# A change to a kernel

A Trainium2 kernel in raw Bass. Each change is traced through the code before it is run; then its result is given, and at the end why.

## The inputs

From the reference program:

~~~python
D_MODEL = 1024
BATCH = 1
SEQ = 512
DEPTH = 1
CHUNK = 64
Q_BLOCK = 128
A_HEADS = 8
A_HEAD_DIM = 64
A_WIDTH = A_HEADS * A_HEAD_DIM
B_HEADS = 8
B_Q_RANK = 256
B_KV_RANK = 128
B_NOPE = 64
B_ROPE = 32
B_V_DIM = 64
B_WIDTH = B_HEADS * B_V_DIM
ROPE_BASE = 10000.0
FFN_HIDDEN = 2816
NORM_EPS = 1e-6
NEG_INF = -1e30
IN_SIZES = (A_WIDTH, A_WIDTH, A_WIDTH, A_HEADS, B_Q_RANK, B_KV_RANK, B_ROPE, D_MODEL, D_MODEL)
IN_WIDTH = 3 * A_WIDTH + A_HEADS + B_Q_RANK + B_KV_RANK + B_ROPE + 2 * D_MODEL
NSA_HEADS = 16
NSA_KV_GROUPS = 2
NSA_HEADS_PER_GROUP = NSA_HEADS // NSA_KV_GROUPS
NSA_HEAD_DIM = 64
CMP_BLOCK = 32
CMP_STRIDE = 16
CMP_HIDDEN = 256
SLC_BLOCK = 64
SLC_TOPN = 16
WINDOW = 512
ROPE_THETA = 500000.0
ROPE_DIM = NSA_HEAD_DIM // 4
FORCED_SCORE = 1.0e4
RET_HEADS = 8
RET_KEY_DIM = 64
RET_VAL_DIM = 128
RET_CHUNK = 128
RET_ROPE_THETA = 10000.0
D_FF = 2816
EPS = 1e-6
GN_EPS = 1e-5
NEG_INF_2 = -1e30
NSA_Q_W = NSA_HEADS * NSA_HEAD_DIM
D_IN = sum(IN_WIDTHS)
def setup_inputs(seed=0):
    out = dict(first_inputs(seed))
    for name, value in second_inputs(seed + 1).items():
        if name != "x":
            out[name + "_2"] = value
    return out
def setup_inputs(seed=0):
    import zlib
    import numpy as np
    out = dict(_drawn_inputs(seed))
    spreads = {}
    factors = {'q_a_norm_g': 8.0,
     'kv_a_norm_g': 6.924,
     'b_gate': 8.0,
     'ffn1_norm_2': 5.867,
     'mix_norm_2': 4.389,
     'cmp_pos_emb_2': 52.201,
     'ret_gn_gain_2': 23.613,
     'ffn2_norm_2': 20.52,
     'final_norm_2': 22.416}
    for name, (base, spread) in spreads.items():
        noise = np.random.default_rng([zlib.crc32(name.encode()), seed]).standard_normal(out[name].shape)
        drawn = base * np.exp(spread * noise) if base else spread * noise
        out[name] = __import__('jax').numpy.asarray(drawn.astype(out[name].dtype))
    for name, factor in factors.items():
        out[name] = (out[name] * factor).astype(out[name].dtype)
    return out
~~~

## The kernel

This version passes the check below. Parts that the changes do not touch are left out, as marked.

~~~python
from contextlib import ExitStack
import numpy as np
import concourse.bass as bass
from concourse import mybir
P = 128
D = 1024
S = 512
KT = D // P
TB = S // P
FF = 2816
FT = FF // P
RING = 4
# ... lines 13 to 43 left out
COLS = {}
# ... lines 45 to 52 left out
def build_program(nc, stream, xt, cols, tables, rows, decays, pos, w2, out):
    top = ExitStack()
    with top:
# ... lines 56 to 70 left out
        ident = sb("ident", [P, P], F32, 88 * K)
        ones = sb("ones", [P, P], F32, 88 * K + 512)
        col = sb("col", [P, P], F32, 89 * K)
# ... lines 74 to 76 left out
        norm_r = sb("norm_r", [P, S], F32, 96 * K)
# ... lines 78 to 99 left out
        banks = [top.enter_context(nc.psum_tensor(f"bank{b}", [P, S], F32)) for b in range(8)]
# ... lines 101 to 113 left out
        def high_part(act, ring, slot, at=slice(0, CW)):
# ... lines 115 to 117 left out
        def low_part(dve, ring, slot, at=slice(0, CW)):
# ... lines 119 to 133 left out
        def mm3(to, a_hi, a_lo, b_hi, b_lo, start=True, stop=True):
            nc.tensor.matmul(to, a_hi, b_hi, start=start, stop=False, skip_group_check=True)
            nc.tensor.matmul(to, a_hi, b_lo, start=False, stop=False, skip_group_check=True)
            return nc.tensor.matmul(to, a_lo, b_hi, start=False, stop=stop, skip_group_check=True)
        def mm2(to, both, first, second, start=True, stop=True):
            nc.tensor.matmul(to, both, first, start=start, stop=False, skip_group_check=True)
            return nc.tensor.matmul(to, both, second, start=False, stop=stop, skip_group_check=True)
        def tile_chunk(slot, to, b_hi, b_lo, at=0, tiles=KT, normed=None):
# ... lines 142 to 148 left out
        norm_sems = {k: sem(f"norm_{k}") for k in ("squared", "summed", "root", "recip", "scaled", "hi", "lo", "low", "added")}
# ... lines 150 to 155 left out
        def scaled_parts(gain):
# ... lines 157 to 165 left out
            def dve_part(dve):
                for k in range(KT):
                    if k >= 4:
                        dve.wait_ge(m["lo"], b["lo"] + k - 3)
                    nc.vector.scalar_tensor_tensor(squares[:, k % 4, :], x[:, k, :], col[:, gain + k:gain + k + 1],
                                                   norm_r[:], ALU.mult, ALU.mult).then_inc(m["scaled"], 1)
# ... lines 172 to 176 left out
                    nc.gpsimd.tensor_tensor(xn_lo[:, k, :], squares[:, k % 4, :], xn_hi[:, k, :],
                                            ALU.subtract).then_inc(m["lo"], 1)
            return act_part, dve_part, pool_part, (m["hi"], b["hi"]), (m["lo"], b["lo"])
        gains_made = sem("gains_made")
        def joint_gains(dve):
            fin, ffn = (col[:, COLS[n]:COLS[n] + KT] for n in ("fin1", "ffn1"))
            weights = col[:, COLS["weights"]:COLS["weights"] + KT]
            nc.vector.tensor_tensor(col[:, COLS["gains"]:COLS["gains"] + KT], fin, ffn, ALU.mult).then_inc(gains_made, 1)
            nc.vector.tensor_tensor(weights, fin, fin, ALU.mult).then_inc(gains_made, 1)
            dve.wait_ge(gains_made, 2)
            nc.vector.tensor_scalar(weights, weights, EPS, None, ALU.add).then_inc(gains_made, 1)
        def joint_root(act):
            act.wait_ge(gains_made, 3)
            weights = col[:, COLS["weights"]:COLS["weights"] + KT]
            nc.scalar.activation(weights, weights, ACT.Sqrt).then_inc(gains_made, 1)
        ffn_sems = {k: sem(f"ffn_{k}") for k in ("scaled", "silu", "product", "hi", "lo", "x", "done")}
        fin_sems = {k: sem(f"fin_{k}") for k in ("square", "added", "summed", "root", "scaled")}
        fin_out = sem("fin_out")
        fin_r = sb("fin_r", [P, S], F32, A0 + 96 * K)
        joint_sq = sb("joint_sq", [P, S], F32, A0 + 42 * K)
        xg_hi = sb("xg_hi", [P, KT, S], F32R, A0 + 16 * K)
# ... lines 198 to 203 stand in the diff
        C1, C3, C2, C4 = range(4)
        S2, S1, S3, S4 = range(4)
        S_AT = ((0, 0), (1, 1), (1, 0), (0, 1))
        S_ORDER = (S1, S2, S4, S3)
        SUM_OF = {S1: 1, S3: 2, S2: 3, S4: 4}
        XZY = ((0, 1, 2), (4, 5, 6))
        assert BODIES == KT
        s_first = sb("s_first", [P, 2, 2, HT * P], F32, A0 + 20 * K)
        s_holes = [sb(f"s_holes{g}", [P, HT, S], F32, (56 + 16 * g) * K) for g in range(2)]
        sp_parts = []
        def next_chunk(sp, n, pairs=0):
            sp.wait_ge(split_lo, 2 * pairs + (n - 1))
            sp.dma_start(w_raw[:, n % 2, :], stream[2 * pairs + n]).then_inc(loaded[n % 2], 16)
        def feed_forward(name, factor, gain, source_done, banks_free, joint=None, closing=None, opened=None):
            first_in, first_down = FIRST[f"{name}_in"], FIRST[f"{name}_down"]
            s, m, f = ffn_sems, norm_sems, fin_sems
            nb = count_up(squared=KT, summed=1, root=1, recip=1, hi=KT, low=KT, added=KT - 1, lo=2)
            first_one, b = ffns[0] == 0, FT * ffns[0]
            x_before, done_before = KT * ffns[0], (KT - 1) * ffns[0]
            ffns[0] += 1
            N_IN, N_DOWN = 4, 4
# ... lines 225 to 270 left out
            lb = count_up(squared=KT, added=KT - 3, summed=1, root=1, recip=1) if closing or opened else None
            ob = count_up(hi=KT, low=KT) if opened else None
            last_bank = banks[2] if opened else banks[0]
            def pe_part(pe):
                slots = []
                for j in range(2):
# ... lines 277 to 280 left out
                    for k in range(KT):
                        pe.wait_ge(m["hi"], nb["hi"] + max(k + 1, banks_free))
                        w = slice(k * P, (k + 1) * P)
                        nc.tensor.matmul(banks[j][:], w_hi[:, slots[j], w], xn_hi[:, k, :], start=k == 0, stop=False,
                                         skip_group_check=True)
                        nc.tensor.matmul(banks[j][:], w_lo[:, slots[j], w], xn_hi[:, k, :], start=False, stop=False,
                                         skip_group_check=True)
                for j in range(2):
                    for k in range(KT):
                        pe.wait_ge(m["low"], nb["low"] + k + 1)
                        last = nc.tensor.matmul(banks[j][:], w_hi[:, slots[j], k * P:(k + 1) * P], xn_lo[:, k, :],
                                                start=False, stop=k == KT - 1, skip_group_check=True)
# ... lines 293 to 297 left out
                for k in range(KT):
                    if k == KT - 2:
                        pe.wait_ge(m["added"], nb["added"] + KT - 1)
                        nc.tensor.matmul(banks[7][:], ones[:], total_sq, start=True, stop=True,
                                         skip_group_check=True).then_inc(m["summed"], 1)
# ... lines 303 to 347 left out
                def down(j, k, start, stop, i=0, n=0):
                    pe.wait_ge(s["lo"], k + (b + 3))
                    slot = ready(pe, first_down, j, i, n)
                    for o in (range(KT) if stop else DOWN_ORDER):
                        if start and o in (0, 4):
                            pe.wait_ge(s["product"], b + FT + 1 + o // 4)
                        if joint and start and o == 7:
                            pe.wait_ge(f["root"], 1)
# ... lines 356 to 361 left out
                if joint:
                    pe.wait_ge(f["added"], KT)
                    nc.tensor.matmul(banks[7][:], ones[:], fin_r[:], start=True, stop=True).then_inc(f["summed"], 1)
# ... lines 365 to 369 left out
                if not lb:
# ... lines 371 to 376 left out
                    slots[j] = ready(pe, first_down, j)
                for o in range(KT):
                    w = slice(o * P, (o + 1) * P)
                    for j in (FT - 2, FT - 1):
                        end = mm3(banks[o][:], w_hi[:, slots[j], w], w_lo[:, slots[j], w], down_hi[:, j % 4, :],
                                  down_lo[:, j % 4, :], False, j == FT - 1)
                        if o == KT - 1:
                            end.then_inc(used, 1)
                    if o < KT - 1:
                        end.then_inc(s["done"], 1)
                if closing:
                    last_scale(pe)
            last_root, last_recip = small[:, 4:4 + TB], small[:, 8:8 + TB]
            def last_scale(pe):
                pe.wait_ge(s["x"], x_before + 1)
                pe.wait_ge(m["added"], lb["added"] + KT - 2)
                pe.wait_ge(m["squared"], lb["squared"] + KT)
                for tb in range(TB):
                    at = slice(tb * P, (tb + 1) * P)
                    nc.tensor.matmul(banks[0][:, tb:tb + 1], total_sq[:, at], ones[:, 0:1], start=True, stop=False,
                                     skip_group_check=True)
# ... lines 398 to 409 stand in the diff
                nc.tensor.matmul(last_bank[:], ones[:], total_sq, start=True, stop=False, skip_group_check=True)
                for k in (KT - 2, KT - 1):
                    pe.wait_ge(m["squared"], lb["squared"] + k + 1)
                    end = nc.tensor.matmul(last_bank[:], ones[:], squares[:, k % 4, :], start=False, stop=k == KT - 1,
                                           skip_group_check=True)
                end.then_inc(m["summed"], 1)
            def act_part(act):
                if joint:
                    act.wait_ge(gains_made, 4)
                for k in range(KT):
                    act.wait_ge(source_done[0], source_done[1] + k)
                    nc.scalar.activation(xn_hi[:, k, :], x[:, k, :], ACT.Identity,
                                         scale=col[:, gain + k:gain + k + 1]).then_inc(m["hi"], 1)
                ahead(high_part, act, first_in, 0)
                for k in range(KT):
                    if k == 2:
                        ahead(high_part, act, first_in, 1)
                    if k >= 4:
                        act.wait_ge(m["added"], nb["added"] + max(k - 4, 1))
                    weight = COLS["weights"] + k
                    nc.scalar.activation(squares[:, k % 4, :], x[:, k, :], ACT.Square,
                                         scale=col[:, weight:weight + 1] if joint else 1.0).then_inc(m["squared"], 1)
                ahead(high_part, act, first_in, 2)
                ahead(high_part, act, first_in, 3)
                for k in range(KT):
                    nc.scalar.activation(scaled_x[:, k, :], x[:, k, :], ACT.Identity,
                                         scale=col[:, gain + k:gain + k + 1]).then_inc(c["gate"], 1)
                act.wait_ge(m["summed"], nb["summed"] + 1)
                nc.scalar.activation(norm_r[:], banks[7][:], ACT.Sqrt,
                                     bias=col[:, COLS["eps2" if joint else "eps"]:COLS["eps2" if joint else "eps"] + 1],
                                     scale=1.0 / D).then_inc(m["root"], 1)
# ... lines 441 to 457 left out
                def snap(n, bank):
                    nc.scalar.activation(snaps[:, n], banks[bank][:, 0:H], ACT.Copy).then_inc(c["gate"], 1)
# ... lines 460 to 490 left out
                for t in range(PLAIN):
# ... lines 492 to 502 left out
                    if joint and t == PLAIN - 1:
                        nc.scalar.activation(fin_r[:], x[:, 0, :], ACT.Square).then_inc(f["added"], 1)
# ... lines 505 to 511 left out
                if joint:
                    act.wait_ge(f["summed"], 1)
                    nc.scalar.activation(fin_r[:], banks[7][:], ACT.Sqrt, bias=col[:, COLS["eps"]:COLS["eps"] + 1],
                                         scale=1.0 / D).then_inc(f["root"], 1)
                with act.Fori(0, FT // 4) as i:
                    for j in range(4):
                        ahead(high_part, act, first_down, j, i, N_DOWN)
                        down_high(j + 2, i * 4 + (j + 2))
                last_of_stream(act, high_part)
                if lb:
                    eps = col[:, COLS["eps"]:COLS["eps"] + 1]
                    nc.scalar.activation(small[:, 0:1], eps, ACT.Sqrt)
                    for k in range(KT):
                        act.wait_ge(s["x"], x_before + k + 1)
                        if k >= 4:
                            act.wait_ge(m["added"], lb["added"] + max(k - 4, 1))
                        nc.scalar.activation(squares[:, k % 4, :], x[:, k, :], ACT.Square).then_inc(m["squared"], 1)
                        if opened:
                            nc.scalar.activation(xg_hi[:, k, :], x[:, k, :], ACT.Identity,
                                                 scale=col[:, opened + k:opened + k + 1]).then_inc(m["hi"], 1)
                    if opened:
                        ahead(high_part, act, FIRST["b2_cmp"], 0)
# ... lines 534 to 539 stand in the diff
                        ahead(part, eng, first_down, j, i, N_DOWN)
            def last_of_stream(eng, part):
                for j in range(FT // 4 * 4, FT):
                    ahead(part, eng, first_down, j)
            def dve_part(dve):
                if first_one:
                    dve.sem_inc(s["product"], 2)
                for k in range(KT):
                    dve.wait_ge(m["hi"], nb["hi"] + k + 1)
                    nc.vector.scalar_tensor_tensor(xn_lo[:, k, :], x[:, k, :], col[:, gain + k:gain + k + 1],
                                                   xn_hi[:, k, :], ALU.mult, ALU.subtract).then_inc(m["low"], 1)
                for j in range(4):
                    ahead(low_part, dve, first_in, j)
                dve.wait_ge(m["root"], nb["root"] + 1)
                nc.vector.reciprocal(norm_r[:], norm_r[:]).then_inc(m["recip"], 1)
                dve.wait_ge(m["recip"], nb["recip"] + 1)
                def normed(to, bank, count):
                    nc.vector.tensor_tensor(to, banks[bank][:], norm_r[:], ALU.mult).then_inc(s["scaled"], 1)
                def gated(to, t, scaled, silus):
                    dve.wait_ge(s["scaled"], scaled)
                    dve.wait_ge(s["silu"], silus)
# ... lines 561 to 568 left out
                def joined(to, bank, n):
                    nc.vector.tensor_tensor(to, banks[bank][:, 0:H], snaps[:, n], ALU.add).then_inc(c["gated"], 1)
                def seven(i, q, more):
# ... lines 572 to 589 left out
                    nc.vector.tensor_tensor(silu[q][:], silu[q][:], norm_r[:], ALU.mult).then_inc(s["scaled"], 1)
                    nc.vector.tensor_tensor(h_tile(i, q, 1), h_tile(i, q, 1), norm_r[:, H:S], ALU.mult)
# ... lines 592 to 594 left out
                    nc.vector.tensor_tensor(h_tile(i, q, 0), banks[x_bank][:, 0:H], norm_r[:, 0:H], ALU.mult
                                            ).then_inc(s["scaled"], 1)
                    gated(h_tile(i, q), q, 4 * i + (2 * (b + PLAIN + q) + 2), 2 * i + (b + PLAIN + q + 1))
                    if joint and q == 1 and more:
                        dve.wait_ge(f["square"], i + 1)
                        dve.wait_ge(f["added"], i + 1)
                        nc.vector.tensor_tensor(fin_r[:], banks[3][:], fin_r[:], ALU.add).then_inc(f["added"], 1)
# ... lines 602 to 631 left out
                if joint:
                    dve.wait_ge(f["root"], 1)
                    nc.vector.reciprocal(fin_r[:], fin_r[:]).then_inc(f["root"], 1)
                    dve.wait_ge(f["root"], 2)
                    for k in range(KT):
                        at = joint + k
                        nc.vector.scalar_tensor_tensor(x[:, k, :], x[:, k, :], col[:, at:at + 1], fin_r[:], ALU.mult,
# ... lines 639 to 641 left out
                for k in range(KT):
                    if k < KT - 1:
                        dve.wait_ge(s["done"], done_before + k + 1)
                    else:
                        finished(dve, first_down, FT - 1)
                    nc.vector.scalar_tensor_tensor(x[:, k, :], banks[k][:], factor, x[:, k, :],
                                                   ALU.mult, ALU.add).then_inc(s["x"], 1)
                    if lb and 2 <= k < KT - 1:
                        squares_to(dve, k - 1)
                if opened:
                    for k in range(KT):
                        dve.wait_ge(m["hi"], ob["hi"] + k + 1)
                        nc.vector.scalar_tensor_tensor(xg_lo[:, k, :], x[:, k, :], col[:, opened + k:opened + k + 1],
                                                       xg_hi[:, k, :], ALU.mult, ALU.subtract).then_inc(m["low"], 1)
                    ahead(low_part, dve, FIRST["b2_cmp"], 0)
                if opened:
                    dve.wait_ge(m["root"], lb["root"] + 1)
                    nc.vector.reciprocal(norm_r[:], norm_r[:]).then_inc(m["recip"], 1)
                    dve.wait_ge(m["recip"], lb["recip"] + 1)
                if closing:
                    squares_to(dve, KT - 2)
# ... lines 663 to 673 stand in the diff
                dve.wait_ge(m["squared"], lb["squared"] + k + 1)
                if k > 1:
                    dve.wait_ge(m["added"], lb["added"] + k - 1)
                nc.vector.tensor_tensor(total_sq, squares[:, 0, :] if k == 1 else total_sq, squares[:, k % 4, :],
                                        ALU.add).then_inc(m["added"], 1)
            def pool_part(pool):
                if first_one:
                    pool.sem_inc(s["lo"], 2)
                pool.wait_ge(m["low"], nb["low"] + KT)
                for k in range(1, KT):
                    pool.wait_ge(m["squared"], nb["squared"] + k + 1)
                    if k > 1:
                        pool.wait_ge(m["added"], nb["added"] + k - 1)
                    nc.gpsimd.tensor_tensor(total_sq, squares[:, 0, :] if k == 1 else total_sq, squares[:, k % 4, :],
                                            ALU.add).then_inc(m["added"], 1)
                def sums(i, q):
                    pool.wait_ge(raw_in[q], 32 * i + (raw_loaded + 32))
                    a11, a12, a21, a22 = (raw_of(n, i, q) for n in (S2, S4, S3, S1))
                    nc.gpsimd.tensor_tensor(a22, a21, a22, ALU.add).then_inc(c["sum"], 1)
                    nc.gpsimd.tensor_tensor(a21, a11, a21, ALU.subtract).then_inc(c["sum"], 1)
                    pool.wait_ge(c["sum"], summed(i, q, 2))
# ... lines 695 to 701 left out
                pool.wait_ge(m["added"], nb["added"] + KT - 1)
                nc.gpsimd.tensor_tensor(t1, b12, b11, ALU.subtract).then_inc(c["sum"], 1)
                nc.gpsimd.tensor_tensor(t3, b22, b12, ALU.subtract).then_inc(c["sum"], 1)
                pool.wait_ge(c["sum"], c0["sum"] + 2)
                nc.gpsimd.tensor_tensor(t2, b22, t1, ALU.subtract).then_inc(c["sum"], 1)
                pool.wait_ge(c["sum"], c0["sum"] + 3)
                nc.gpsimd.tensor_tensor(t4, b21, t2, ALU.subtract).then_inc(c["sum"], 1)
                pool.wait_ge(c["sum"], c0["sum"] + 4)
                for i in range(2):
                    for q in range(2):
                        sums(i, q)
                with pool.Fori(2, BODIES) as i:
                    for q in range(2):
                        sums(i, q)
                def down_low(j, k):
                    pool.wait_ge(s["hi"], k + (b + 1))
                    nc.gpsimd.tensor_tensor(down_lo[:, j % 4, :], h[:, bass.ds(k * S, S)], down_hi[:, j % 4, :],
                                            ALU.subtract).then_inc(s["lo"], 1)
                for j in range(2):
                    down_low(j, j)
                finished(pool, first_in, 2 * FT - 1)
# ... lines 723 to 728 stand in the diff
                if odd:
                    next_chunk(sp, first_chunk)
                with sp.Fori((first_chunk + odd) // 2, at // 2) as i:
                    for n in range(2):
                        next_chunk(sp, n, i)
                if at % 2:
                    next_chunk(sp, at - 1)
                sp.wait_ge(m["added"], nb["added"] + KT - 1)
                raw_to(sp, 0, 0)
                for n in range(2):
                    next_chunk(sp, at + n)
                sp.wait_ge(c["sum"], c0["sum"] + 4)
                raw_to(sp, 0, 1)
                for n in range(2, 4):
                    next_chunk(sp, at + n)
                sp.wait_ge(c["lo"], part_made("lo", 0, 0, 4))
                raw_to(sp, 1, 0)
                with sp.Fori(1, BODIES - 1) as i:
                    for n in range(2):
                        next_chunk(sp, at + n, 2 * i)
                    sp.wait_ge(c["lo"], part_made("lo", i - 1, 1, 4))
# ... lines 750 to 763 left out
            recip_done = (m["recip"], lb["recip"] + 1) if lb else None
# ... lines 765 to 833 left out
        def attention(q_raw, k_raw, v_raw, y_tile, scale, latent, fg):
# ... lines 835 to 841 left out
            def score(pe, h):
# ... lines 843 to 846 left out
                for place_of, qb in enumerate(SCORE_ORDER):
# ... lines 848 to 851 left out
                    else:
                        mm2(score_bank(qb), q_both[:, at], k_own[h % 2][:, 0:n], k_mixed[:, 0:n], True, False)
                        last = nc.tensor.matmul(score_bank(qb)[:, qb * P:n], ident_r[:], tri_r[:], start=False,
                                                stop=True, skip_group_check=True)
                    last.then_inc(s["scored"], 1)
            def units_pe(pe, turns_free=None):
                def turn(h, kb):
                    at_least(pe, s["lo"], 4 * h + kb - 1, z["lo"])
                    for qb in range(kb, TB):
                        if kb == 0:
                            pe.wait_ge(s["scaled"], 4 * h + qb + 1 + z["scaled"])
                        last = nc.tensor.transpose(banks[4 + kb % 2][:, (qb - kb) * P:(qb - kb + 1) * P],
                                                   prob[:, h % 2, OFF[qb] + kb * P:OFF[qb] + (kb + 1) * P], ident[:])
# ... lines 865 to 936 left out
            def exps(act, h, blocks):
                act.wait_ge(s["negated"], h + 1 + z["negated"])
                for qb in blocks:
                    at = prob[:, h % 2, scores_rows(qb)]
                    n = 4 * (h % 2) + qb
                    nc.scalar.activation(at, at, ACT.Exp, bias=neg_top[:, n:n + 1], scale=scale,
# ... lines 943 to 977 left out
            def biased(dve, h):
# ... lines 979 to 990 left out
                nc.vector.tensor_scalar(neg_top[:, n:n + 4], top_s[:, n:n + 4], -scale, None,
# ... lines 992 to 1000 left out
                    nc.vector.tensor_scalar(at, at, inverse[:, n:n + 1], None, ALU.mult).then_inc(s["scaled"], 1)
            def units_dve(dve, between):
                for h in range(HEADS1):
# ... lines 1004 to 1021 left out
                    nc.vector.tensor_tensor(gate_out[:, h % 2, :], banks[3][:], norm_r[:], ALU.mult).then_inc(s["cleared"], 1)
# ... lines 1023 to 1036 left out
        def mixer1():
# ... lines 1038 to 1040 left out
            nb = count_up(squared=KT, summed=1, root=1, recip=1, hi=KT, low=KT, added=KT - 1)
            total_sq = hid[:]
            b = count_up(squared=3, summed=2, root=2, recip=2, scaled=3, hi=3, lo=3)
# ... lines 1044 to 1056 left out
            def pe_part(pe):
                pair_by_parts(pe, fq, (banks[0], banks[1]), xn_hi, xn_lo, (m["hi"], nb["hi"]), (m["low"], nb["low"]))
                for j in range(2, 8):
# ... lines 1060 to 1062 left out
                    for k in range(KT):
                        if j == 3 and k == KT // 2:
                            pe.wait_ge(m["added"], nb["added"] + KT - 1)
                            nc.tensor.matmul(banks[7][:], ones[:], total_sq, start=True, stop=True,
                                             skip_group_check=True).then_inc(m["summed"], 1)
# ... lines 1068 to 1077 left out
                pe.wait_ge(m["recip"], nb["recip"] + 1)
                for tb in range(TB):
                    last = nc.tensor.transpose(banks[7][:, tb:tb + 1], norm_r[0:1, tb * P:(tb + 1) * P], ident[0:1, 0:1])
# ... lines 1081 to 1084 left out
                def cumulated():
                    for tb in range(TB):
                        for n, part in enumerate((lft_hi, lft_lo)):
                            last = nc.tensor.matmul(banks[3][0:8, tb * P:S], part[:, 8 * tb:8 * tb + 8], cumul[:, 0:S - tb * P],
                                                    start=tb == 0 and n == 0, stop=tb == TB - 1 and n == 1,
                                                    skip_group_check=True)
                    last.then_inc(a["lft_t"], 1)
                pe.wait_ge(a["token"], 2)
                for j in range(4):
                    slot = ready(pe, fv, j)
                    for t in range(2):
                        if j == 2 and t == 1:
# ... lines 1097 to 1099 left out
                            for k in range(3):
                                last = nc.tensor.matmul(banks[1 + k // 2][:], ones[:], c_sq[:, k, :], start=k != 1, stop=k != 0)
                                if k:
                                    last.then_inc(m["summed"], 1)
                        if j == 3 and t == 0:
                            pe.wait_ge(m["root"], b["root"] + 2)
# ... lines 1106 to 1109 left out
                        for tb in range(TB):
                            at = slice(tb * P, (tb + 1) * P)
                            last = mm3(banks[4 + tb][:], xn_hi[:, k, at], xn_lo[:, k, at], w_hi[:, slot, w],
                                       w_lo[:, slot, w], k == 0, k == KT - 1)
                    last.then_inc(used, 1)
                    if j == 1:
                        pe.wait_ge(a["c"], 3)
                        pe.wait_ge(a["f_dve"], 4)
                        for tb in range(TB):
                            last = nc.tensor.transpose(banks[3][:, 8 * tb:8 * tb + 8],
                                                       forget[0:8, 0, tb * P:(tb + 1) * P], ident[0:8, 0:8])
# ... lines 1121 to 1124 left out
                for j in range(4):
# ... lines 1126 to 1149 left out
                    if j == 2:
                        for tb in range(TB):
                            pe.wait_ge(a["mk"], tb + 1)
                            at = slice(tb * P, (tb + 1) * P)
                            last = mm3(banks[4 + tb][:], c_hi[:, 2, at], c_lo[:, 2, at], w_hi[:, slot, 0:S],
                                       w_lo[:, slot, 0:S])
                            last.then_inc(a["ready"] if tb < 3 else used, 1)
# ... lines 1157 to 1163 left out
            def act_part(act):
                for k in range(KT):
# ... lines 1166 to 1169 left out
                    nc.scalar.activation(xn_hi[:, k, :], x[:, k, :], ACT.Identity,
                                         scale=col[:, COLS["mix1"] + k:COLS["mix1"] + k + 1]).then_inc(m["hi"], 1)
# ... lines 1172 to 1180 left out
                nc.scalar.activation(norm_r[:], banks[7][:], ACT.Sqrt, bias=col[:, COLS["eps"]:COLS["eps"] + 1],
                                     scale=1.0 / D).then_inc(m["root"], 1)
# ... lines 1183 to 1193 left out
                nc.scalar.activation(forget[0:8, 3, :], forget[0:8, 2, :], ACT.Ln,
                                     bias=col[0:8, COLS["one"]:COLS["one"] + 1]).then_inc(a["f_act"], 1)
# ... lines 1196 to 1210 left out
                for n, width in enumerate((256, 128)):
                    act.wait_ge(m["summed"], b["summed"] + n + 1)
                    nc.scalar.activation(c_r[:, n, :], banks[1 + n][:], ACT.Sqrt, bias=col[:, COLS["eps"]:COLS["eps"] + 1],
                                         scale=1.0 / width).then_inc(m["root"], 1)
# ... lines 1215 to 1257 left out
            def dve_part(dve):
# ... lines 1259 to 1264 left out
                for k in range(KT):
# ... lines 1266 to 1269 left out
                    nc.vector.scalar_tensor_tensor(xn_lo[:, k, :], x[:, k, :], col[:, gain:gain + 1], xn_hi[:, k, :],
# ... lines 1271 to 1274 left out
                dve.wait_ge(m["root"], nb["root"] + 1)
                nc.vector.reciprocal(norm_r[:], norm_r[:]).then_inc(m["recip"], 1)
                dve.wait_ge(m["recip"], nb["recip"] + 1)
                dve.wait_ge(consts_in, 80)
                for j in range(8):
# ... lines 1280 to 1282 left out
                    nc.vector.tensor_tensor(qk_raw[:, j, :], banks[j % 7][:], norm_r[:], ALU.mult).then_inc(a["qk"], 1)
                    if j == 2:
                        dve.wait_ge(a["pos"], 16)
                        step(nc.vector.tensor_copy(rope_s[r, :], rope_i[r, :]))
                        step(nc.vector.tensor_scalar(rope_s[r, :], rope_s[r, :], col[r, COLS["freq"]:COLS["freq"] + 1], None,
# ... lines 1288 to 1296 left out
                for j in range(3):
                    ahead(low_part, dve, fc, j)
                    finished(dve, fc, j)
                    nc.vector.tensor_tensor(y1[:, 4 + j, :], banks[1 + j][:], norm_r[:], ALU.mult).then_inc(a["c"], 1)
# ... lines 1301 to 1309 left out
                nc.vector.tensor_tensor(forget[0:8, 0, :], banks[0][0:8, :], norm_r[0:8, :], ALU.mult
                                        ).then_inc(a["f_dve"], 1)
                nc.vector.tensor_tensor(y1[64:P, 7, :], banks[0][64:P, :], norm_r[64:P, :], ALU.mult).then_inc(a["fk"], 1)
                dve.wait_ge(a["f_dve"], 1)
                nc.vector.tensor_scalar(forget[0:8, 0, :], forget[0:8, 0, :], col[0:8, COLS["bf"]:COLS["bf"] + 1], None,
# ... lines 1315 to 1324 left out
                step(nc.vector.tensor_scalar(rope_s[r, :], rope_s[r, :], col[r, COLS["sgn"]:COLS["sgn"] + 1], None,
# ... lines 1326 to 1339 left out
                for tb in range(TB):
                    nc.vector.tensor_scalar(v_raw[:, tb, :], banks[4 + tb][:], r_token[:, tb:tb + 1], None, ALU.mult
                                            ).then_inc(a["v"], 1)
                a_scaled(dve, 0)
                def between_a(dve, h):
                    if h == 0:
                        dve.wait_ge(a["cum"], 16)
                    if h in (1, 2):
                        dve.wait_ge(m["root"], b["root"] + h)
                        nc.vector.reciprocal(c_r[:, h - 1, :], c_r[:, h - 1, :]).then_inc(m["recip"], 1)
                    if h == 3:
                        dve.wait_ge(m["recip"], b["recip"] + 2)
                        for k in range(3):
                            nc.vector.scalar_tensor_tensor(y1[:, 4 + k, :], y1[:, 4 + k, :], col[:, C_GAINS[k]:C_GAINS[k] + 1],
# ... lines 1354 to 1364 left out
                for tb in range(TB):
                    made(dve, 2, tb, 4, 10)
                    nc.vector.tensor_copy(mv[:, tb, :], banks[4 + tb][:]).then_inc(a["mv"], 1)
# ... lines 1368 to 1375 left out
            def pool_part(pool):
# ... lines 1377 to 1390 left out
                nc.gpsimd.tensor_copy(ident_r[:], ident[:]).then_inc(s["mask"], 1)
# ... lines 1392 to 1470 left out
        def merge_one():
# ... lines 1472 to 1505 left out
            def act_part(act):
# ... lines 1507 to 1512 left out
                for T in range(KT):
                    ahead(high_part, act, fm, T)
                    act.wait_ge(gates_in[(0, 1, 0, 0, 1, 1, 0, 0)[T]], (16, 16, 32, 32, 32, 32, 48, 48)[T])
                    for g in range(2):
                        at = COLS["bgate"] + g * KT + T
                        nc.scalar.activation(m1_temp(T, g), m1_temp(T, g), ACT.Sigmoid, bias=col[:, at:at + 1]
# ... lines 1519 to 1629 left out
        def mixer2(n_mix2, x_done, last_sum, recip_done, opened):
# ... lines 1631 to 1649 left out
            def cmp_pe(pe):
                slots = []
                for j in range(2):
                    slots.append(ready(pe, fc, j))
                    for k in range(KT):
# ... lines 1655 to 1657 left out
                        nc.tensor.matmul(banks[j][:], w_hi[:, slots[j], w], xg_hi[:, k, :], start=k == 0, stop=False,
                                         skip_group_check=True)
                        nc.tensor.matmul(banks[j][:], w_lo[:, slots[j], w], xg_hi[:, k, :], start=False, stop=False,
                                         skip_group_check=True)
                    if j == 0:
                        last_sum(pe)
                for j in range(2):
                    for k in range(KT):
                        if j == 0:
                            pe.wait_ge(norm_sems["low"], opened["low"] + k + 1)
                        last = nc.tensor.matmul(banks[j][:], w_hi[:, slots[j], k * P:(k + 1) * P], xg_lo[:, k, :],
                                                start=False, stop=k == KT - 1, skip_group_check=True)
# ... lines 1670 to 1678 left out
            def cmp_dve(dve):
                dve.wait_ge(*recip_done)
                for kv in range(2):
                    finished(dve, fc, kv)
                    nc.vector.tensor_tensor(ck[:, 2 * kv, :], banks[kv][:], norm_r[:], ALU.mult).then_inc(ck_copied, 1)
# ... lines 1684 to 1693 left out
            def block_sums(kv):
                for g in range(2):
                    for half in range(2):
                        r = slice(64 * half, 64 * half + 64)
                        view = ck[r, 2 * kv + (g != half), :].rearrange("p (n k two) -> p two k n", k=8, two=2)[:, half]
                        for a in range(2):
                            at = COLS["pos"] + 8 * a
                            emb = col[r, at:at + 8].rearrange("p (k o) -> p k o", o=1).to_broadcast([64, 8, 31])
                            yield blk[r, kv, 8 * a:8 * a + 8, 32 * g:32 * g + 31], view[:, :, a:a + 31], emb
            def pe_part(pe):
                for j in range(2):
                    slot = ready(pe, fv, j)
                    for n in range(4):
                        k, w = 4 * j + n, slice(n * 256, (n + 1) * 256)
                        pe.wait_ge(n_lo[0], n_lo[1] + k + 1)
                        for tb in range(TB):
                            at = slice(tb * P, (tb + 1) * P)
                            last = mm3(banks[4 + tb][:, 0:256], xn_hi[:, k, at], xn_lo[:, k, at], w_hi[:, slot, w],
# ... lines 1712 to 1715 left out
                def folded(kv):
                    pe.wait_ge(t["hid"], kv + 1)
                    for half in range(2):
                        last = nc.tensor.matmul(banks[6 + kv][:, 64 * half:64 * half + 64],
                                                pre[:, kv, half * P:(half + 1) * P], fold, start=True, stop=True,
                                                skip_group_check=True)
                    last.then_inc(t["pre"], 1)
                def compressed_k():
                    pe.wait_ge(t["gelu"], 2)
                    for half in range(2):
                        last = nc.tensor.matmul(banks[6][:, 128:192], w2_sb[:, half, :], hidden_k[:, half, :],
                                                start=half == 0, stop=half == 1, skip_group_check=True)
                    last.then_inc(t["kv"], 1)
                def compressed_v():
                    pe.wait_ge(t["gelu"], 4)
                    pe.wait_ge(t["kc"], 4)
                    for g in range(2):
                        for half in range(2):
                            last = nc.tensor.matmul(banks[6][:, 192 + g * P:192 + (g + 1) * P], hidden_v[:, half, g, :],
                                                    w2_sb[:, 2 + half, :], start=half == 0, stop=half == 1,
                                                    skip_group_check=True)
# ... lines 1737 to 1745 left out
                for c in range(8):
                    kv, part = c // 4, c % 4
                    kq_chunk(c)
                    if c == 0:
                        pe.wait_ge(t["gate"], 1)
                        pe.wait_ge(t["v"], 4)
                        for tb in range(TB):
                            last = nc.tensor.transpose(banks[6][:, 48 * tb:48 * tb + 48], gate_fm[0:48, tb * P:(tb + 1) * P],
                                                       ident[0:48, 0:48])
# ... lines 1755 to 1763 left out
                    for n in range(4):
                        k, w = 4 * part + n, slice(n * 256, (n + 1) * 256)
                        both = blk_parts[:, kv, k].rearrange("p t n -> p (t n)")
                        nc.tensor.matmul(banks[4 + kv][:, 0:256], both, w_hi[:, slot, w], start=k == 0, stop=False,
                                         skip_group_check=True)
                        last = nc.tensor.matmul(banks[4 + kv][:, 0:256], both, w_lo[:, slot, w], start=False,
                                                stop=k == 15, skip_group_check=True)
# ... lines 1771 to 1824 left out
            def dve_part(dve):
# ... lines 1826 to 1833 left out
                for tb in range(TB):
                    nc.vector.tensor_copy(nv[:, tb, :], banks[4 + tb][:, 0:256]).then_inc(t["v"], 1)
                ahead(low_part, dve, fg, 0)
                dve.wait_ge(t["tables"], 128)
                nc.vector.tensor_tensor(fold, ident[:, 0:64], ident[:, 64:P], ALU.add)
                for n in range(10):
# ... lines 1840 to 1852 left out
                    bank = bank_of(n)
                    nc.vector.stream_shuffle(swapped[:, n % 2, :], bank[:], SWAP8).then_inc(q["swapped"], 1)
                    if n >= 2:
                        nc.vector.tensor_tensor(nqk[:, n - 2, :], bank[:], nsa_c[:], ALU.mult).then_inc(q["out"], 1)
                    else:
                        for g in range(2):
                            r = slice(64 * g, 64 * g + 64)
                            last = nc.vector.tensor_tensor(nqk[r, 2 * n + 8 + g, :], bank[r, :], nsa_c[r, :], ALU.mult)
# ... lines 1861 to 1923 left out
        def sparse_attention(start):
# ... lines 1925 to 1968 left out
            def pe_part(pe):
                pe.wait_ge(s["zero"], 1)
                def turn(U, kb):
                    at_least(pe, s["lo"], 4 * U + kb - 1, z["lo"])
                    for qb in range(kb, TB):
                        if kb == 0:
                            pe.wait_ge(s["scaled"], 4 * U + qb + 1 + z["scaled"])
                        last = nc.tensor.transpose(banks[4 + kb % 2][:, (qb - kb) * P:(qb - kb + 1) * P],
                                                   nprob[:, U % 2, OFF[qb] + kb * P:OFF[qb] + (kb + 1) * P], ident[:])
# ... lines 1978 to 1984 left out
                def compressed_turn(i, j):
# ... lines 1986 to 1988 left out
                    for qb in range(TB):
                        last = nc.tensor.transpose(banks[7][:, qb * P:(qb + 1) * P],
                                                   cpad[:, j, qb * P:(qb + 1) * P], ident[:])
# ... lines 1992 to 1998 left out
                def retained_values(i):
                    pe.wait_ge(s["cleared"], 4 * i + 1)
                    pe.wait_ge(s["c_lo"], 2 * i + 1)
                    for tb in range(TB):
                        at = slice(tb * P, (tb + 1) * P)
                        last = nc.tensor.matmul(banks[7][:, at], rv_t[:, at], centre[:], start=True, stop=True,
                                                skip_group_check=True)
# ... lines 2006 to 2093 left out
            def centring(dve):
                nc.vector.tensor_scalar(centre[:], ident[:], 1.0 / P, None, ALU.subtract).then_inc(s["zero"], 1)
            def compressed_exps(act, i, j):
                act.wait_ge(s["c_dve"], 11 * (2 * i + j) + 5)
                nc.scalar.activation(csc[:, j], csc[:, j], ACT.Exp, scale=0.125).then_inc(s["c_exp"], 1)
            def exps(act, U, blocks):
                act.wait_ge(s["negated"], U + 1 + z["negated"])
                for qb in blocks:
                    at = nprob[:, U % 2, scores_rows(qb)]
                    n = 4 * (U % 2) + qb
                    nc.scalar.activation(at, at, ACT.Exp, bias=neg_top[:, n:n + 1], scale=0.125,
# ... lines 2105 to 2244 left out
                    nc.vector.tensor_scalar(at, at, inverse[:, n:n + 1], None, ALU.mult).then_inc(s["scaled"], 1)
# ... lines 2246 to 2342 left out
        def retention(nsa):
            s = {k: sem(f"ret_{k}") for k in ("staged_hi", "staged_lo", "scored", "weighted", "hi", "lo", "summed",
                                              "out", "square", "var", "root", "recip", "done", "gated", "cleared")}
# ... lines 2346 to 2388 left out
            def pe_part(pe):
# ... lines 2390 to 2403 left out
                def squares_summed(h):
                    pe.wait_ge(s["square"], h + 1)
                    at_least(pe, s["root"], h)
                    nc.tensor.matmul(banks[5][:], ones[:], gn_sq[:], start=True, stop=True).then_inc(s["var"], 1)
# ... lines 2408 to 2426 left out
            def act_part(act):
# ... lines 2428 to 2433 left out
                def rooted(h):
                    act.wait_ge(s["var"], h + 1)
                    at_least(act, s["done"], h)
                    nc.scalar.activation(gn_r[:], banks[5][:], ACT.Sqrt, bias=col[:, COLS["gneps"]:COLS["gneps"] + 1],
                                         scale=1.0 / P).then_inc(s["root"], 1)
# ... lines 2439 to 2490 left out
            def dve_part(dve, joined):
# ... lines 2492 to 2501 left out
                def normalise(h):
                    dve.wait_ge(s["root"], h + 1)
                    nc.vector.reciprocal(gn_r[:], gn_r[:]).then_inc(s["recip"], 1)
                    dve.wait_ge(s["recip"], h + 1)
                    dve.wait_ge(s["out"], h + 1)
                    at = COLS["ret"] + h
                    nc.vector.scalar_tensor_tensor(r_raw[:, h, :], r_raw[:, h, :], col[:, at:at + 1], gn_r[:], ALU.mult,
# ... lines 2509 to 2547 left out
        def pair_by_parts(pe, first, to, b_hi, b_lo, high, low):
            slots = []
            for j in range(2):
                slots.append(ready(pe, first, j))
                for k in range(KT):
# ... lines 2553 to 2555 left out
                    nc.tensor.matmul(to[j][:], w_hi[:, slots[j], w], b_hi[:, k, :], start=k == 0, stop=False,
                                     skip_group_check=True)
                    nc.tensor.matmul(to[j][:], w_lo[:, slots[j], w], b_hi[:, k, :], start=False, stop=False,
                                     skip_group_check=True)
            for j in range(2):
                for k in range(KT):
                    if j == 0:
                        pe.wait_ge(low[0], low[1] + k + 1)
                    last = nc.tensor.matmul(to[j][:], w_hi[:, slots[j], k * P:(k + 1) * P], b_lo[:, k, :], start=False,
                                            stop=k == KT - 1, skip_group_check=True)
                last.then_inc(used, 1)
        def merge_two(ret, r_low):
# ... lines 2568 to 2581 left out
            def pe_part(pe):
# ... lines 2583 to 2587 left out
                pe.wait_ge(ret["root"], KT)
# ... lines 2589 to 2664 left out
        block = top.enter_context(nc.Block())
        @block.sync
        def _(sp):
            sp.dma_start(col[:], cols[:, P:2 * P]).then_inc(col_in, 16)
            for piece in range(4):
                if piece % 2 == 0:
                    sp.dma_start(w_raw[:, piece // 2, :], stream[piece // 2]).then_inc(loaded[piece // 2], 16)
                tiles = slice(2 * piece, 2 * piece + 2)
                sp.dma_start(x[:, tiles], xt.rearrange("p (k s) -> p k s", s=S)[:, tiles]).then_inc(x_in[piece], 16)
            sp.dma_start(ident[:], cols[:, 0:P]).then_inc(consts_in, 16)
            sp.dma_start(bias_tri[:], tables[:, S:2 * S]).then_inc(consts_in, 16)
            sp.dma_start(bias_chunk[:], tables[:, 2 * S:3 * S]).then_inc(consts_in, 16)
            sp.dma_start(cumul_raw[:], tables[:, 0:S]).then_inc(consts_in, 16)
            sp.dma_start(w2_sb[:], w2.rearrange("p (t d) -> p t d", d=P)).then_inc(consts_in, 16)
            chunk = 2
            for sp_part in sp_parts:
                chunk = sp_part(sp, chunk)
            if chunk % 2:
                next_chunk(sp, chunk)
            with sp.Fori((chunk + 1) // 2, CHUNKS // 2) as i:
                for n in range(2):
# ... lines 2686 to 2693 stand in the diff
        def _(act):
            act.wait_ge(consts_made, 1)
            nc.scalar.activation(small[:, 0:1], ones[:, 0:1], ACT.Copy)
            act.wait_ge(col_in, 16)
            for part in parts:
                part[0](act)
        @block.tensor
        def _(pe):
            pe.sem_inc(used, RING)
            pe.wait_ge(consts_made, 1)
            for part in parts:
                part[1](pe)
        @block.vector
        def _(dve):
            nc.vector.memset(ones[:], 1.0).then_inc(consts_made, 1)
            dve.wait_ge(col_in, 16)
            for part in parts:
                part[2](dve)
        @block.gpsimd
        def _(pool):
            for part in parts:
# ... lines 2715 to 2730 left out
    at = np.cumsum([0, 512, 512, 512, 8, 256, 128, 32, D, D])
# ... lines 2732 to 2764 left out
    row, at = np.arange(P)[:, None], np.arange(S)[None, :]
# ... lines 2766 to 2773 left out
    at = np.cumsum([0, D, P, P, P, P, P, P, 48, S, S, D, D, D, D])
# ... lines 2775 to 2830 left out
~~~

## The check

Each version is built for the chip and then run in the instruction-level simulator with its race detector on. The run must end, and the outputs must be finite and agree with the reference within bounds. A version can fail by a data race, a semaphore race, a deadlock, NaN or inf, wrong values, a read of memory that it has not written, or a refusal by the build. The simulator fills memory that was never written with NaN and refuses most reads of bytes that still belong to an earlier tile.

## Change 1, to the kernel above

~~~diff
--- before.py
+++ after.py
@@ -198,6 +198,7 @@
         xg_lo = sb("xg_lo", [P, KT, S], F32R, A0 + 44 * K)
         ffns = [0]
         PLAIN = 6
+        SHARED = 2
         SEVENS = FT - PLAIN
         BODIES = SEVENS // 2
         UPPER = slice(HT * P, CW)
@@ -398,12 +399,9 @@
                     end = nc.tensor.matmul(banks[0][:, tb:tb + 1], squares[:, (KT - 1) % 4, at], ones[:, 0:1],
                                            start=False, stop=True, skip_group_check=True)
                 end.then_inc(m["summed"], 1)
-                for tb in range(TB):
-                    at = slice(tb * P, (tb + 1) * P)
-                    pe.wait_ge(m["recip"], lb["recip"] + 2 + tb)
-                    end = nc.tensor.matmul(banks[1][:, at], ones[:], norm_r[:, at], start=True, stop=True,
-                                           skip_group_check=True)
-                end.then_inc(m["summed"], 1)
+                pe.wait_ge(m["recip"], lb["recip"] + 1 + TB)
+                nc.tensor.matmul(banks[1][:], ones[:], norm_r[:], start=True, stop=True,
+                                 skip_group_check=True).then_inc(m["summed"], 1)
             def last_sum(pe):
                 pe.wait_ge(s["x"], x_before + (3 if opened else 1))
                 pe.wait_ge(m["added"], lb["added"] + KT - 3)
@@ -534,6 +532,15 @@
                     act.wait_ge(m["summed"], lb["summed"] + 1)
                     root, of = (norm_r[:], last_bank[:]) if opened else (last_root, banks[0][:, 0:TB])
                     nc.scalar.activation(root, of, ACT.Sqrt, bias=eps, scale=1.0 / D).then_inc(m["root"], 1)
+                if closing:
+                    act.wait_ge(m["recip"], lb["recip"] + 1)
+                    for tb in range(TB // 2, TB):
+                        nc.scalar.activation(norm_r[:, tb * P:(tb + 1) * P], ident[:], ACT.Identity,
+                                             scale=last_recip[:, tb:tb + 1]).then_inc(m["recip"], 1)
+                    for k in range(KT - SHARED, KT):
+                        nc.scalar.activation(x[:, k, :], x[:, k, :], ACT.Identity, scale=col[:, closing + k:closing + k + 1])
+                    act.wait_ge(m["summed"], lb["summed"] + 2)
+                    nc.scalar.activation(fin_r[:], banks[1][:], ACT.Copy).then_inc(f["root"], 1)
             def stream_down(eng, part):
                 with eng.Fori(0, FT // 4) as i:
                     for j in range(4):
@@ -663,11 +670,11 @@
                     dve.wait_ge(m["root"], lb["root"] + 1)
                     nc.vector.reciprocal(last_recip, last_root).then_inc(m["recip"], 1)
                     dve.wait_ge(m["recip"], lb["recip"] + 1)
-                    for tb in range(TB):
+                    for tb in range(TB // 2):
                         nc.vector.tensor_scalar(norm_r[:, tb * P:(tb + 1) * P], ident[:], last_recip[:, tb:tb + 1], None,
                                                 ALU.mult).then_inc(m["recip"], 1)
                     dve.wait_ge(m["summed"], lb["summed"] + 2)
-                    for k in range(KT):
+                    for k in range(KT - SHARED):
                         nc.vector.scalar_tensor_tensor(x[:, k, :], x[:, k, :], col[:, closing + k:closing + k + 1],
                                                        banks[1][:], ALU.mult, ALU.mult).then_inc(fin_out, 1)
             def squares_to(dve, k):
@@ -723,6 +730,10 @@
                 with pool.Fori(0, FT // 4) as i:
                     for j in range(4):
                         down_low(j + 2, i * 4 + (j + 2))
+                if closing:
+                    pool.wait_ge(f["root"], 3)
+                    for k in range(KT - SHARED, KT):
+                        nc.gpsimd.tensor_tensor(x[:, k, :], x[:, k, :], fin_r[:], ALU.mult).then_inc(f["scaled"], 1)
             def sp_part(sp, first_chunk):
                 at = first_in + 2 * PLAIN
                 odd = first_chunk % 2
@@ -2686,8 +2697,11 @@
                     next_chunk(sp, n, i)
             if CHUNKS % 2:
                 next_chunk(sp, CHUNKS - 1)
-            for k in range(8):
-                sp.wait_ge(fin_out, k + 1)
+            for k in (0, 1, 2, 3, 6, 4, 5, 7):
+                if k < KT - SHARED:
+                    sp.wait_ge(fin_out, k + 1)
+                else:
+                    sp.wait_ge(fin_sems["scaled"], k + 1 + SHARED)
                 sp.dma_start(out[:, k * S:(k + 1) * S], x[:, k, :]).then_inc(stored, 16)
             sp.wait_ge(stored, 16 * KT)
         @block.scalar
~~~

### Trace

1. Hunks in order.
 - `SHARED = 2` is a new constant.
 - `last_scale`: four quarter matmuls into `banks[1]`, each behind its own `m["recip"]` wait, become one 512-column matmul behind `lb["recip"] + 1 + TB`.
 - ACT, closing: writes `norm_r` columns 256 to 511, scales `x` tiles 6 and 7 in place, copies `banks[1]` to `fin_r`, increments `f["root"]`.
 - DVE: writes `norm_r` quarters 0 and 1, and scales `x` tiles 0 to 5.
 - Pool: multiplies `x` tiles 6 and 7 by `fin_r`, increments `f["scaled"]`.
 - SP: stores in the order 0, 1, 2, 3, 6, 4, 5, 7, with two waits moved to `fin_sems["scaled"]`.

2. Count of `m["recip"]` from `lb["recip"]` = L. The DVE `reciprocal(last_recip, last_root)` gives L+1. DVE adds 2 (`range(TB // 2)`) and ACT adds 2 (`range(2, 4)`), total L+5. PE waits for L+1+4 = L+5, so all four quarters must be in. Can the L+1 waits on DVE and ACT be met by another increment? The four quarter writes lie behind those waits themselves, so only the reciprocal can bring the value to L+1. The interleaving of the four later increments does not matter, because the only later wait needs the full sum.

3. `norm_r` content. ACT computes `scale * ident` with `scale=last_recip[:, tb:tb + 1]`, a [128,1] column of `small`. Columns 8 to 11 of `small` are written by the reciprocal, which ACT waits for. Each quarter is a diagonal matrix, as DVE makes it: zeros times a finite reciprocal stay zero. `ones` transposed times this gives each token's factor on all 128 partitions. One matmul of N=512 fp32 fills one 2 KiB bank, which the PSUM limit allows.

4. Old readers of `norm_r`. The DVE reads it in the gate products earlier in this feed-forward. Could the new ACT write overtake one? Those products feed `h`, then the down matmuls, then `s["x"]`; ACT has waited `x_before + k + 1` up to k = 7, and the DVE reciprocal it also waits for comes later still. The write is ordered behind them.

5. PE before the `banks[1]` matmul. The removed waits were L+2 to L+5; the new one equals the last of them. The old content of `banks[1]` is read by the DVE update of `x` tile 1. `last_scale` waits for `m["squared"]` at `lb["squared"] + KT`, and the eighth square follows `s["x"]` at `x_before + 8`, so that read is over. The first `m["summed"]` increment, after the `banks[0]` matmuls, precedes the second; ACT's root waits for +1 and the new users for +2. The wait for +2 cannot be met early.

6. `x` tiles 6 and 7 on ACT. Their last DVE writes are covered by the same `s["x"]` waits. ACT's own Square reads of them precede `m["squared"]`, which PE needs before the sums from which `m["recip"]` follows, so the in-place write comes after completed reads. The DVE now stops at tile 5, so no other writer remains.

7. The two scalings carry no `then_inc`. Is Pool ordered after them? Pool waits for `f["root"]`, which comes from a later ACT instruction. The Trainium skill, on PSUM, calls the ScalarE queue strict FIFO, so the last of the three finishing covers the two before it. The DVE code relies on the same in-order finish: `h_tile(i, q, 1)` has no increment and its successor's is waited for. Within each tile ACT does no read after write.

8. `f["root"]` values. In the joint feed-forward ACT adds 1 and DVE adds 1; the waits there are absolute, 1 and 2, so there is one joint call. The closing copy brings 3, and Pool waits for 3. `f["scaled"]`: the joint loop makes 8 updates of `x`; its increment stands in an unprinted line. With 8 there, Pool gives 9 and 10, and SP waits for 6+1+2 = 9 and 7+1+2 = 10. These constants fit exactly one increment per tile.

9. SP and `fin_out`. DVE gives 1 to 6; SP waits for 1, 2, 3, 4, then `scaled` 9, then 5, 6, then 10. No producer waits for a store, so the order cannot close a cycle. Eight stores of 16 meet `stored` at 128.

10. `fin_r`, [128, 512] F32. It is written in full by ACT before Pool reads it. Does something in the closing feed-forward live on its bytes? In the joint call `fin_r` holds data through the down phase, so the down phase's buffers leave it alone; here it is written only after that phase. Pool reads SBUF only, so its ban from PSUM is kept.

11. `banks[1]` now has two readers. DVE and ACT both start on `m["summed"]` at +2: six `scalar_tensor_tensor` reads and one ACT `Copy`, with nothing between the engines. Bytes: reads against reads, so neither changes what the other sees. As a bank: the Trainium skill's PSUM page says that on silicon ScalarE and VectorE reads of one bank and quadrant at once raise `PSUM_COLLISION`. That is a real hazard on the chip. The check runs in the simulator, though; a detector of accesses that conflict by a write has nothing to report here, while one that holds any two engines apart per bank would. Nothing shown settles which.

12. Progress. ACT needs `recip` L+1 from DVE, DVE needs `root` from ACT earlier, PE needs both engines' quarters, and both then wait for PE. Each quarter write comes before its engine's wait for `summed` +2, so the chain runs through. Pool's new wait comes at the end of its part.

13. Weighing: counts, ordering and values all close. The riskiest access is ACT's `Copy` of `banks[1]` beside the DVE reads. For data it is closed by `act.wait_ge(m["summed"], lb["summed"] + 2)`, behind the only write; the unordered pair is read against read. If the detector counts that as a bank conflict, the failure would be B. No value, hang or build fault was found, so a pass is somewhat the likelier forecast.

Verdict before the run: it passes the check (chance of passing: 59 in 100).

### Result

The version failed with a data race.

~~~text
PsumBankConflict: PSUM bank conflict (core 0): Activation READ(bank1) and the earlier DVE READ(bank1) both use PSUM bank 1, partitions 0-31, and nothing orders them: the earlier instruction is DVE instruction #2453 and engine Activation is only synchronized with DVE instructions through #2447.
Prior Instruction I-17930 : DVE TensorScalarPtr out=[dt.float32@x_52_set+2560:[[4096, 128], [1, 512]]] in=[dt.float32@x_52_set+2560:[[4096, 128], [1, 512]], dt.float32@col_57_set+80:[[128, 128], [1, 1]], dt.float32@bank1_set:[[512, 128], [1, 512]]] op0=AluOpType.mult reverse0=False op1=AluOpType.mult reverse1=False apply_transpose=False is_tensor_scalar_addr=False is_scalar_tensor_tensor=True is_tensor_tensor_scan=False negate_second_output=False  update:S[fin_out]++1
Current Instruction I-4514 : ACT Activation wait:S[norm_summed]>=9 out=[dt.float32@fin_r_81_set:[[512, 128], [1, 512]]] in=[dt.float32@bank1_set:[[512, 128], [1, 512]], 0, 1, 0] func=ActivationFunctionType.Copy  update:S[fin_root]++1
~~~

## Trying a fix

Step 11 found it: ACT's `Copy` and DVE #2453, tile 5's scaling (`x` offset 2560), both read `banks[1]`; ACT's synchronization with DVE ends at #2447. The readers need an order or separate banks. `banks[2]`, drained before `last_scale`, keeps them parallel; a DVE wait would not.

~~~diff
--- before.py
+++ after.py
@@ -401,6 +401,7 @@
                 end.then_inc(m["summed"], 1)
                 pe.wait_ge(m["recip"], lb["recip"] + 1 + TB)
-                nc.tensor.matmul(banks[1][:], ones[:], norm_r[:], start=True, stop=True,
-                                 skip_group_check=True).then_inc(m["summed"], 1)
+                for bank in (1, 2):
+                    nc.tensor.matmul(banks[bank][:], ones[:], norm_r[:], start=True, stop=True,
+                                     skip_group_check=True).then_inc(m["summed"], 1)
             def last_sum(pe):
                 pe.wait_ge(s["x"], x_before + (3 if opened else 1))
@@ -540,6 +541,6 @@
                     for k in range(KT - SHARED, KT):
                         nc.scalar.activation(x[:, k, :], x[:, k, :], ACT.Identity, scale=col[:, closing + k:closing + k + 1])
-                    act.wait_ge(m["summed"], lb["summed"] + 2)
-                    nc.scalar.activation(fin_r[:], banks[1][:], ACT.Copy).then_inc(f["root"], 1)
+                    act.wait_ge(m["summed"], lb["summed"] + 3)
+                    nc.scalar.activation(fin_r[:], banks[2][:], ACT.Copy).then_inc(f["root"], 1)
             def stream_down(eng, part):
                 with eng.Fori(0, FT // 4) as i:
~~~

DVE alone reads `banks[1]` after `summed` +2, and ACT alone reads `banks[2]` after +3. The eighth square orders the DVE update that read `banks[2]` before the new matmul. The extra increment follows the one DVE counts, so that wait stays sound. The remaining risk is the bytes of `fin_r` in the closing call and the unprinted `f["scaled"]` count, neither reached for certain before this stop; both probably hold. Chance of passing: 85 in 100.

The patched version passed the check.

The run confirms that the patched version passes; it was not run on a chip. The patch cures the fault: each reader has its own bank, and both keep their share of the work. It costs one more 512-column matmul and a second bank, and the Copy now waits for both matmuls. The pass also fits the forecast's guess about `fin_r` and the unprinted `f["scaled"]` count. No other printed place needs mending.

## Why change 1 failed

The rule comes from the PSUM page of the Trainium skill, and the run bears it out: two different engines must not use one bank and 32-partition quadrant at once, and reads against reads count. Before the change DVE alone read this product, so its own queue was enough. A chip would be harmed whenever the reads overlap (not run): the page measures `PSUM_COLLISION` for this pairing, mostly with wrong data.

The trace in hindsight. Step 11 went wrong, and step 13 carried it into the forecast. Step 11 found the exact pair and cited the page, then left it open: "Nothing shown settles which". The page it cited counts reads against reads, and the check fails a version for a data race, so the pair should have weighed as a failure. The printed waits showed the rest: ACT and DVE wait for the same `lb["summed"] + 2`, with nothing after either that orders the two engines.

In step 13, "counts, ordering and values all close" is false of ordering: the same step goes on to call this pair unordered. In step 6, "no other writer remains" leaves out Pool, which later writes `x` tiles 6 and 7; step 7 puts Pool behind ACT, so no fault follows from it.

The counts in steps 2, 8 and 9 agree with the printed lines. Steps 8 and 9 also rest on eight increments of `f["scaled"]` in a line that is not printed; the pass of the patched version, which waits for 9 and 10, fits them. The trace named no second fault, and the runs showed none.

To carry over. When a change lets another engine use a PSUM bank, list every engine that touches the bank. For each two of them that use the same 32-partition quadrant, look for waits that order their accesses, directly or through a third engine, two reads included; a shared wait on the producer orders neither reader against the other.
